# A change to a kernel

A Trainium2 kernel in raw Bass. Each change is traced through the code before it is run; then its result is given, and at the end why.

## The inputs

From the reference program:

~~~python
D_MODEL = 1024
BATCH = 1
SEQ = 1024
DEPTH = 1
CHUNK = 64
D_MLSTM = D_MODEL // 2
D_POOL = D_MODEL - D_MLSTM
N_HEADS = 4
HEAD_DIM = D_MLSTM // N_HEADS
CONV_WIDTH = 4
POOL_WINDOWS = (2, 4, 8, 16)
N_POOL_GROUPS = len(POOL_WINDOWS)
POOL_GROUP_DIM = D_POOL // N_POOL_GROUPS
N_EXPERT_GROUPS = 4
EXPERTS_PER_GROUP = 8
N_EXPERTS = N_EXPERT_GROUPS * EXPERTS_PER_GROUP
TOP_K = 2
D_EXPERT = D_MODEL // 2
MOE_BLOCK = 128
EPS = 1e-6
COL_U = 0
COL_V = COL_U + D_MLSTM
COL_O = COL_V + D_MLSTM
COL_I = COL_O + D_MLSTM
COL_F = COL_I + N_HEADS
COL_P = COL_F + N_HEADS
IN_COLS = COL_P + D_POOL
N_MIXERS = 3
N_HEADS_2 = 16
HEAD_DIM_2 = D_MODEL // N_HEADS_2
Q_BLOCK = 128
SG_CHUNK = 128
SG_WIDTH = D_MODEL
SG_GROUPS = 8
SG_GROUP_DIM = SG_WIDTH // SG_GROUPS
CONV_WIDTH_2 = 31
D_FF = 4 * D_MODEL
N_A = (DEPTH + 2) // N_MIXERS
N_B = (DEPTH + 1) // N_MIXERS
N_C = DEPTH // N_MIXERS
_drawn_inputs = setup_inputs
def setup_inputs(seed=0):
    out = dict(first_inputs(seed))
    for name, value in second_inputs(seed + 1).items():
        if name != "x":
            out[name + "_2"] = value
    return out
def setup_inputs(seed=0):
    import zlib
    import numpy as np
    out = dict(_drawn_inputs(seed))
    spreads = {}
    factors = {'b_igate': 200.0,
     'mlstm_norm_g': 3.845,
     'b_pool': 3.77,
     'b_router_group': 4.393,
     'b_router_expert': 4.141,
     'final_g': 2.733,
     'norm_mix_2': 7.982,
     'fox_q_norm_2': 8.0,
     'fox_k_norm_2': 8.0,
     'norm_mlp_2': 8.0}
    for name, (base, spread) in spreads.items():
        noise = np.random.default_rng([zlib.crc32(name.encode()), seed]).standard_normal(out[name].shape)
        drawn = base * np.exp(spread * noise) if base else spread * noise
        out[name] = jnp.asarray(drawn.astype(out[name].dtype))
    for name, factor in factors.items():
        out[name] = (out[name] * factor).astype(out[name].dtype)
    return out
~~~

## The kernel

This version passes the check below. Parts that the changes do not touch are left out, as marked.

~~~python
from contextlib import ExitStack
import concourse.bass as bass
from concourse import mybir
F32 = mybir.dt.float32
F32R = mybir.dt.float32r
I32 = mybir.dt.int32
U32 = mybir.dt.uint32
BF16 = mybir.dt.bfloat16
ALU = mybir.AluOpType
ACT = mybir.ActivationFunctionType
X = mybir.AxisListType.X
P = 128
S = 1024
D = 1024
TT = S // P
KT = D // P
# ... lines 17 to 24 left out
NE = 32
EG = 4
EPG = NE // EG
NG = EG + NE
DE = 512
JT = DE // P
MINB = S * 2 // P
MAXB = S * 2 // P + NE
# ... lines 33 to 38 left out
def build(nc, a, out):
    top = ExitStack()
    with top:
        def sbuf(ctx, name, shape, dt=F32):
            return ctx.enter_context(nc.sbuf_tensor(name, shape, dt))
        sems = []
        def phase(f, *more, free=True):
            def sem(name):
                sems.append(nc.alloc_semaphore(name))
                return sems[-1]
            f(nc, a, sbuf, sem, psum, bank, ident, ones, mhalf, mods, *more)
            if free:
                nc.clear_and_free_semaphores(sems)
                nc.all_engine_barrier()
                sems.clear()
        psum = top.enter_context(nc.psum_tensor("psum", [P, 8, HALF], F32))
        bank = [psum[:, i, :] for i in range(8)]
        ident = sbuf(top, "ident", [P, P])
        ones = sbuf(top, "ones", [P, P])
        mhalf = sbuf(top, "minus_half", [P, 1])
        mods = nc.dram_tensor("modulation_rows", [12, D], F32, kind="Internal").ap()
        normed_dram = nc.dram_tensor("normed_rows", [S, D], F32, kind="Internal").ap()
        moe_dram = nc.dram_tensor("expert_rows", [MAXB * P, D], F32, kind="Internal").ap()
        f_dram = nc.dram_tensor("log_forget_sums", [HF, S], F32, kind="Internal").ap()
        heads_dram = nc.dram_tensor("heads_outputs", [D, S], F32, kind="Internal").ap()
        rows_dram = (nc.dram_tensor("decay_rows", [TT, HM * P], F32, kind="Internal").ap(),
                     nc.dram_tensor("inter_rows", [TT, HM * P], F32, kind="Internal").ap(),
                     nc.dram_tensor("state_decays", [1, TT * HM], F32, kind="Internal").ap())
        x1_dram = nc.dram_tensor("first_residual", [S, D], F32, kind="Internal").ap()
        x2_dram = nc.dram_tensor("second_residual", [S, D], F32, kind="Internal").ap()
        x3_dram = nc.dram_tensor("third_residual", [S, D], F32, kind="Internal").ap()
        parts = nc.dram_tensor("hidden_parts", [7, FF // (4 * P), P, 2, HALF], F32, kind="Internal").ap()
        stored = nc.alloc_semaphore("heads_stored")
        gated = nc.alloc_semaphore("w_out_gated")
        arena = (nc.sbuf_base + 31) // 32 * 32
        def place(name, kb, shape, dt=F32):
            return nc.alloc_sbuf_tensor_at(name, shape, dt, offset=arena + kb * 1024)
        grow = place("fox_gate_row", 34, [P, D])
        o_ahead = [place(f"fox_out_o_{k}", kb, [P, D]) for k, kb in enumerate((70, 78, 38, 46, 54, 62, 86))]
        w_ahead = [place(f"fox_w_out_{k}", kb, [P, D]) for k, kb in enumerate((74, 82, 42, 50, 58, 66))]
        with ExitStack() as xs:
            chosen = (sbuf(xs, "group_logits", [P, TT, 8]), sbuf(xs, "group_max", [P, TT, 8]), sbuf(xs, "expert_max", [P, TT, 8]),
                      sbuf(xs, "expert_onehot", [P, 2, TT, NE], BF16), sbuf(xs, "membership", [P, TT, NE], BF16), sbuf(xs, "iota_32", [P, NE]))
            phase(mixer, x1_dram, normed_dram, moe_dram, rows_dram, chosen)
            late = sbuf(xs, "late_rows", [P, LATE])
            rows_i = sbuf(xs, "slot_rows", [P, 2, TT], I32)
            gate2 = sbuf(xs, "token_gates", [P, TT, 2])
            w_qkv = sbuf(xs, "w_qkv", [P, KT // 2, 3 * P])
            idb = sbuf(xs, "ident_bf16", [P, P], BF16)
            cm = sbuf(xs, "causal_bf16", [P, P], BF16)
            phase(moe, x1_dram, normed_dram, moe_dram, late, rows_i, gate2, w_qkv, idb, cm, chosen)
            phase(attention, x1_dram, moe_dram, x2_dram, f_dram, heads_dram, late, rows_i, gate2, w_qkv, idb, cm, stored, gated, grow, o_ahead, w_ahead, free=False)
        phase(fox_out_mlp, place, x2_dram, heads_dram, x3_dram, parts, stored, gated, grow, o_ahead, w_ahead, out)
def mixer(nc, a, sbuf, sem, psum, bank, ident, ones, mhalf, mods, x1_dram, normed_dram, moe_dram, rows_dram, chosen):
    w_in = a["w_in"][0]
    w_in_pk = w_in.rearrange("(p k) n -> p k n", k=KT)
    DM = HM * P
    decay_dram, inter_dram, aprev_dram = rows_dram
    gl8, gm8, em8, oh, mem, io = chosen
    with ExitStack() as ctx:
        ucT = sbuf(ctx, "ucT", [P, HM, S])
        sgo = sbuf(ctx, "sigmoid_oT", [P, HM, S])
        vaug = sbuf(ctx, "v_aug", [P, TT, HM, P + 1])
        yT = sbuf(ctx, "yT", [P, 2 * HM, S])
# ... lines 103 to 127 left out
        lg_row = sbuf(ctx, "router_logits", [P, NE])
# ... lines 129 to 152 left out
        s_x = [sem(f"y_x{n}") for n in range(4)]
# ... lines 154 to 186 left out
        o_wh, o_wl, o_yh, o_yl, o_ph, o_pl, o_pool, o_mm = [sem("o_" + n) for n in
            ("w_high", "w_low", "y_high", "y_low", "pool_high", "pool_low", "pool_used", "mm")]
        c_q, c_ut, c_qc, c_uw, c_qs, c_s, c_dl, c_de, c_st, c_n, c_u, c_state = [sem("r_" + n) for n in
# ... lines 190 to 199 left out
        place = {g: i + 1 for i, g in enumerate(groups)}
# ... lines 201 to 207 left out
        def turned(t):
            b = 4 + 2 * (t % 2)
            return psum[:, b:b + 2, :].rearrange("p b (k t) -> p (b k) t", t=P)
        def chunk(c):
            return slice(c * P, (c + 1) * P)
        num = psum[:, 3:5, 0:2 * (P + 1)].rearrange("p b (h e) -> p b h e", e=P + 1)
        def pairs(col):
            return col.rearrange("p (b h) -> p b h", h=2)
        with nc.Block() as block:
            @block.sync
            def _(sp):
# ... lines 219 to 222 left out
                def x_tile(t):
# ... lines 224 to 226 left out
                    sp.dma_start(xr[:, t % 4, :], a["x"][0, t * P:(t + 1) * P, :]).then_inc(s_x[t % 4], 16)
# ... lines 228 to 251 left out
                for l, c in enumerate((a["c"], a["c_2"])):
# ... lines 253 to 306 left out
                sp.dma_start(grow, mods[GATE_A:GATE_A + 1, :].to_broadcast([P, D])).then_inc(d_gate, 16)
# ... lines 308 to 312 left out
                sp.dma_start(shift2, mods[SHIFT_F:SHIFT_F + 1, :].to_broadcast([P, D])).then_inc(d_rows, 16)
# ... lines 314 to 319 left out
                sp.wait_ge(o_wl, 6)
                sp.dma_start(scale2, mods[SCALE_F:SCALE_F + 1, :].to_broadcast([P, D])).then_inc(d_rows, 16)
                sp.wait_ge(o_wg, 8)
                sp.dma_start(gain2, a["norm2_g"].to_broadcast([P, D])).then_inc(d_rows, 16)
                sp.wait_ge(o_wl, 8)
                x_again(0)
                for i in range(1, TT + 2):
                    if i >= 2:
                        sp.wait_ge(n_x1, i - 1)
                        sp.dma_start(x1_dram[(i - 2) * P:(i - 1) * P, :], xt[:, i % 2, :]).then_inc(d_x1[i % 2], 16)
                    if 1 <= i < TT - 1:
                        rows(i + 1)
                    if i >= 2:
                        sp.wait_ge(n_xn, i - 1)
                        sp.dma_start(normed_dram[(i - 2) * P:(i - 1) * P, :], xn[:, i % 2, :]).then_inc(d_xn[i % 2], 16)
                    if i < TT:
                        x_again(i)
                for u in range(2):
                    sp.wait_ge(d_x1[u], 16 * (TT // 2))
                    sp.wait_ge(d_xn[u], 16 * (TT // 2))
                sp.wait_ge(d_zero, 16 * TT)
            @block.gpsimd
            def _(pool):
                pool.memset(bt[:], 0.0).then_inc(z, 1)
                pool.memset(zrow[:], 0.0).then_inc(z, 1)
                pool.memset(ones[:], 1.0).then_inc(idm, 1)
                pool.memset(ident[:], 0.0).then_inc(idm, 1)
                pool.memset(mhalf[:], -0.5).then_inc(idm, 1)
                pool.memset(mprev[:], 0.0).then_inc(z, 1)
                pool.memset(gl8[:], NEG).then_inc(z, 1)
                pool.iota(io[:], [[1, NE]], base=0, channel_multiplier=0, allow_small_or_imprecise_dtypes=True).then_inc(z, 1)
                pool.iota(fix[:], [[0, HM], [1, 16]], base=1, channel_multiplier=0, allow_small_or_imprecise_dtypes=True).then_inc(z, 1)
                pool.wait_ge(idm, 3)
                pool.affine_select(out=ident[:], in_=ident[:], compare_op=ALU.not_equal, fill=1.0, base=0,
                                   pattern=[[-1, P]], channel_multiplier=1).then_inc(idm, 1)
                for t in range(TT):
# ... lines 356 to 358 left out
                    pool.tensor_tensor(stat[:, t, 1:2], stat[:, t, 0:1], mhalf[:], ALU.pow).then_inc(s_rs, 1)
# ... lines 360 to 418 left out
                for i in range(TT + 2):
# ... lines 420 to 422 left out
                    if n >= 0:
# ... lines 424 to 426 left out
                        pool.tensor_tensor(stat[:, n, 1:2], stat[:, n, 0:1], mhalf[:], ALU.pow).then_inc(n_rs, 1)
                    if i < TT:
# ... lines 429 to 435 left out
                        pool.tensor_tensor(cst[:, 4, :], cst[:, 3, :], mhalf[:].to_broadcast([P, HM]), ALU.pow).then_inc(c_rs, 1)
# ... lines 437 to 441 left out
            def _(act):
                act.dma_start(prow[0:16, :], a["conv_w"][0].rearrange("w (t p) -> (w t) p", p=P)).then_inc(par, 16)
                for n, name in enumerate(("conv_b", "mlstm_norm_g", "mlstm_skip", "b_pool", "pool_scale")):
# ... lines 445 to 447 left out
                loaded = [0, 0]
                def square(t):
                    act.wait_ge(s_x[t % 4], 16 * (t // 4 + 1))
# ... lines 451 to 456 left out
                def high(n):
                    loaded[n % 2] += 32 if tiles[n][0] == "g" else 16
                    act.wait_ge(wl[n % 2], loaded[n % 2])
# ... lines 460 to 483 left out
                def mod_row(b):
# ... lines 485 to 488 left out
                    act.activation(mrow, psum[0:1, 6:8, :].rearrange("p b n -> p (b n)"), ACT.Copy).then_inc(s_me, 1)
                    act.wait_ge(s_me, b + 1)
                    act.dma_start(mods[6 * l + q:6 * l + q + 1, :], mrow).then_inc(s_mw, 16)
# ... lines 492 to 501 left out
                act.activation(shift, psum[:, 0:2, :].rearrange("p b n -> p (b n)"), ACT.Copy).then_inc(s_shift, 1)
# ... lines 503 to 568 left out
                for i in range(TT + 2):
# ... lines 570 to 589 left out
                    if 1 <= i <= TT:
                        nb = (MAXB - MINB) // TT
                        at = (MINB + (i - 1) * nb) * P
                        act.dma_start(moe_dram[at:at + nb * P, :].rearrange("(b p) n -> p b n", p=P),
                                      zeros.unsqueeze(1).to_broadcast([P, nb, D])).then_inc(d_zero, 16)
# ... lines 595 to 609 left out
                    if i < TT:
                        act.wait_ge(c_rc, i + 1)
                        if i >= 1:
                            act.wait_ge(o_yl, i)
# ... lines 614 to 625 left out
            def _(dve):
# ... lines 627 to 667 left out
                def link(ins):
                    ins.then_inc(r_ch, 1)
                    links[0] += 1
                    dve.wait_ge(r_ch, links[0])
# ... lines 672 to 691 left out
                for j in range(KT // 2):
                    dve.tensor_scalar(qk[:, j, :], ones[:], csil[:, 0, 2 * j + 1:2 * j + 2], None, ALU.mult).then_inc(s_cb, 1)
# ... lines 694 to 707 left out
                dve.scalar_tensor_tensor(gain, psum[:, 2:4, :].rearrange("p b n -> p (b n)"), 1.0, spare[:, 3, :], ALU.add, ALU.mult).then_inc(s_gain, 1)
# ... lines 709 to 722 left out
                for g in range(HM):
                    dve.tensor_scalar(fix[:, g, :], fix[:, g, :], float(2 << g), 1.0, ALU.mult, ALU.max).then_inc(s_fix, 1)
# ... lines 725 to 770 left out
                for i in range(TT + 3):
                    y, n, lg = i - 1, i - 2, i - 3
                    b = n % 2
                    if 0 <= n < TT:
                        dve.wait_ge(o_mm, n + 1)
                        dve.wait_ge(d_x[b], 16 * (n // 2 + 1))
                        dve.tensor_tensor(xt[:, b, :], xt[:, b, :], psum[:, 5:7, :].rearrange("p b n -> p (b n)"), ALU.add).then_inc(n_x1, 1)
# ... lines 778 to 791 left out
                    if 1 <= i < TT:
                        dve.wait_ge(c_qc, i + 1)
                        dve.wait_ge(d_int, 16 * i)
                        if i >= 2:
                            dve.wait_ge(c_n, i)
# ... lines 797 to 801 left out
                    if i < TT:
                        dve.wait_ge(c_de, i + 1)
                        dve.wait_ge(c_s, i + 1)
                        if i >= 1:
                            dve.wait_ge(c_n, i)
                        dve.tensor_tensor(st, bank[2], de[i % 2], ALU.mult).then_inc(c_st, 1)
                    if 0 <= y < TT:
                        dve.wait_ge(o_yh, y + 1)
                        dve.tensor_tensor(yl[:, 0:HM, :], by_head(hn), yh[:, 0:HM, :].bitcast(F32), ALU.subtract).then_inc(o_yl, 1)
# ... lines 811 to 833 left out
                    if i < TT:
                        dve.wait_ge(o_ph, i + 1)
                        dve.tensor_tensor(yl[:, HM:KT, :], yT[:, HM:KT, chunk(i)], yh[:, HM:KT, :].bitcast(F32), ALU.subtract).then_inc(o_pl, 1)
                        dve.wait_ge(c_n, i + 1)
# ... lines 838 to 859 left out
                        dve.scalar_tensor_tensor(cst[:, 5, :], cst[:, 4, :], float(P) ** 0.5, cst[:, 1, :], ALU.mult, ALU.mult).then_inc(c_cf, 1)
# ... lines 861 to 866 left out
            def _(pe):
# ... lines 868 to 902 left out
                pe.transpose(bank[7][:, 0:36], prow, ident[0:36, 0:36]).then_inc(pc, 1)
# ... lines 904 to 935 left out
                for n in range(2, NT):
# ... lines 937 to 942 left out
                    for b in range(len(later)):
                        if summed_in[b] == n:
# ... lines 945 to 947 left out
                            for hf in range(2):
                                ins = pe.matmul(bank[6 + hf][0:1, :], ones[:, 0:1], acc[:, b % 2, hf * HALF:(hf + 1) * HALF], start=True, stop=True)
                            ins.then_inc(s_ms, 1)
                    if n == 2:
                        pe.wait_ge(s_wqk, 32)
                        for b, w in enumerate((wq, wk)):
                            for h in range(HM):
                                ins = pe.transpose(bank[4 + b][:, h * P:(h + 1) * P], w[:, h, :], ident[:])
# ... lines 956 to 961 left out
                    if n == first["p"]:
                        pe.wait_ge(r_exp, 2)
                        pe.wait_ge(s_qc, 3)
                        for t in range(TT):
                            ins = pe.transpose(bank[4 + t // 4][:, (t % 4) * P:(t % 4 + 1) * P], zrow[:, 0, chunk(t)], ident[:])
# ... lines 967 to 981 left out
                def turn_normed(n, g):
                    for k in range(4 * g, 4 * g + 4):
                        ins = pe.transpose(bank[7][:, (k % 4) * P:(k % 4 + 1) * P], xn[:, n % 2, k:D:KT], ident[:])
# ... lines 985 to 987 left out
                for i in range(TT + 3):
                    o, n, lg = i - 1, i - 2, i - 3
                    if i < TT:
# ... lines 991 to 997 left out
                        for h in range(HM):
                            ins = pe.transpose(bank[1][:, h * P:(h + 1) * P], ucT[:, h, chunk(i)], ident[:])
                        ins.then_inc(c_ut, 1)
                    if 0 <= o < TT:
                        pe.wait_ge(o_pl, o + 1)
# ... lines 1003 to 1015 left out
                    if 0 <= lg < TT:
# ... lines 1017 to 1021 left out
                        pe.matmul(bank[7][:, 0:NG], ones[0:1, :], br[:], start=False, stop=True).then_inc(n_lg, 1)
                    if 0 <= o < TT:
                        out_product((6, 7), o_pool)
                    if i < TT:
# ... lines 1026 to 1039 left out
                        ins.then_inc(c_n, 1)
# ... lines 1041 to 1049 left out
                    if 0 <= o < TT:
                        pe.wait_ge(o_yl, o + 1)
                        out_product((0, 1), None)
                    if 0 <= n < TT:
                        pe.wait_ge(n_ht, 2 * n + 1)
                        turn_normed(n, 1)
                    if 0 <= o < TT:
                        out_product((2, 3), o_mm)
                    if i < TT:
                        pe.wait_ge(c_hn, i + 1)
                        for h in range(HM):
                            ins = pe.transpose(bank[2][:, h * P:(h + 1) * P], hn[:, h * P:(h + 1) * P], ident[:])
                        ins.then_inc(c_h, 1)
def moe(nc, a, sbuf, sem, psum, bank, ident, ones, mhalf, mods, x1_dram, normed_dram, moe_dram, late, rows_i, gate2, w_qkv, idb, cm, chosen):
    gl8, gm8, em8, oh, mem, io = chosen
    with ExitStack() as ctx:
        slots = sbuf(ctx, "slots", [P, MAXB + 1], I32)
        bexp = sbuf(ctx, "block_expert", [1, MAXB], I32)
        npair = sbuf(ctx, "block_pairs", [1, 1], I32)
        WE = KT * DE
        raw = {m: sbuf(ctx, "w_" + m, [P, WE]) for m in ("gate", "up", "down")}
        ld = {m: sem("b_load_" + m) for m in raw}
        dram = {"gate": a["w_expert_gate"][0].rearrange("e (p k) n -> e p (k n)", k=KT),
                "up": a["w_expert_up"][0].rearrange("e (p k) n -> e p (k n)", k=KT),
                "down": a["w_expert_down"][0].rearrange("e (p j) n -> e p (j n)", j=JT)}
        def load(sp, kind, e):
            sp.dma_start(raw[kind][:], dram[kind][bass.ds(e, 1)].rearrange("o p n -> (o p) n")).then_inc(ld[kind], 16)
        with ExitStack() as c2:
            wh = sbuf(c2, "w_high", [P, 2, WE], F32R)
            wl = sbuf(c2, "w_low", [P, 2, WE], F32R)
            xg = sbuf(c2, "gathered", [P, 2, D])
            hTh = sbuf(c2, "block_hT_high", [P, KT, P], F32R)
            hTl = sbuf(c2, "block_hT_low", [P, KT, P], F32R)
            sg = sbuf(c2, "silu", [P, DE])
            gg = sbuf(c2, "gated", [P, DE])
            gTh = sbuf(c2, "gatedT_high", [P, JT, P], F32R)
            gTl = sbuf(c2, "gatedT_low", [P, JT, P], F32R)
# ... lines 1087 to 1099 left out
            onerow = sbuf(c2, "ones_row", [P, NE])
            cnt = sbuf(c2, "counts", [P, NE])
            rest = sbuf(c2, "count_rest", [P, NE])
            nb = sbuf(c2, "padded_counts", [P, NE])
            ends = sbuf(c2, "padded_ends", [P, NE])
            starts = sbuf(c2, "padded_starts", [P, NE])
            cmp_ = sbuf(c2, "block_compare", [P, NE])
# ... lines 1107 to 1109 left out
            rank = sbuf(c2, "rank_all", [P, TT, NE])
            t3 = sbuf(c2, "onehot_product", [P, 2, TT, NE])
# ... lines 1112 to 1117 left out
            turned = psum[:, 0:2, :].rearrange("p b n -> p (b n)")
# ... lines 1119 to 1126 left out
            grow = late[:, 0:D]
            w_pk = a["fox_w_in_2"][0].rearrange("(p k) n -> p k n", k=KT)
            s_x = [sem("b_gather0"), sem("b_gather1")]
# ... lines 1130 to 1132 left out
            HW_ = WE // 2
            def over(x, n):
                return x.unsqueeze(len(x.shape)).to_broadcast([*x.shape, n])
# ... lines 1136 to 1141 left out
            def over_blocks(eng, body):
                before_last = eng.value_load(npair[0:1, 0:1], min_val=MINB // 2 - 1, max_val=MAXB // 2 - 1)
# ... lines 1144 to 1149 left out
            def split_high(act, kind, n, s, par, halves=(0, 1)):
                act.wait_ge(ld[kind], n * 16 + 16)
                for c in halves:
                    if not isinstance(s, int) or s >= 2:
                        act.wait_ge(s_us, s * 2 + (c - 3))
                    half = slice(c * HW_, (c + 1) * HW_)
                    act.activation(wh[:, par, half], raw[kind][:, half], ACT.Copy).then_inc(s_wh, 1)
            def split_low(dve, kind, s, par, halves=(0, 1)):
                for c in halves:
                    dve.wait_ge(s_wh, s * 2 + (c + 1))
                    half = slice(c * HW_, (c + 1) * HW_)
                    dve.tensor_tensor(wl[:, par, half], raw[kind][:, half], wh[:, par, half].bitcast(F32), ALU.subtract).then_inc(s_wl, 1)
            with nc.Block() as block:
                @block.sync
                def _(sp):
                    sp.wait_ge(t_be, 1)
                    e0 = sp.value_load(bexp[0:1, 0:1], min_val=0, max_val=NE - 1)
                    load(sp, "gate", e0)
                    e1 = sp.value_load(bexp[0:1, 1:2], min_val=0, max_val=NE - 1)
                    sp.wait_ge(s_x[0], 16)
                    load(sp, "up", e0)
                    load(sp, "down", e0)
                    sp.wait_ge(t_np, 1)
                    for s, kind in enumerate(("gate", "up")):
                        sp.wait_ge(s_wl, 2 * s + 2)
                        load(sp, kind, e1)
                    for n, row in enumerate((mods[GATE_F:GATE_F + 1, :], a["final_g"].rearrange("(o n) -> o n", o=1), a["norm_mix_2"],
                                             mods[6 + SHIFT_A:7 + SHIFT_A, :], mods[6 + SCALE_A:7 + SCALE_A, :])):
                        sp.dma_start(late[:, n * D:(n + 1) * D], row.to_broadcast([P, D])).then_inc(t_gr, 16)
                    def expert(m):
                        return sp.value_load(bexp[0:1, bass.ds(m, 1)], min_val=0, max_val=NE - 1)
                    def follow(kinds, at, e_before, e_now):
                        with sp.If(e_now != e_before):
                            for kind in kinds:
                                sp.wait_ge(s_wl, at[kind] * 2 + 2)
                                sp.sem_inc(s_own2, 1)
                                load(sp, kind, e_now)
                        with sp.Else():
                            for kind in kinds:
                                sp.wait_ge(s_wl, at[kind] * 2 + 2)
                                sp.sem_inc(ld[kind], 16)
                    def loads(n, u, left):
                        if left >= 1:
                            e1 = expert(n + 1)
                            if left >= 2:
                                e2 = expert(n + 2)
                                follow(("gate", "up"), {"gate": gate_at(n + 1), "up": up_at(n + 1)}, e1, e2)
                                follow(("down",), {"down": down_at(n, left)}, expert(n), e1)
                            else:
                                sp.wait_ge(s_wl, gate_at(n + 1) * 2 + 2)
                                sp.sem_inc(s_own2, 1)
                                sp.dma_start(raw["gate"][:], dram["down"][bass.ds(e1, 1)].rearrange("o p n -> (o p) n")).then_inc(ld["gate"], 16)
                    over_blocks(sp, loads)
                    for g in range(3):
                        sp.dma_start(w_qkv[:, :, g * P:(g + 1) * P], w_pk[:, 0:4, g * D:g * D + P]).then_inc(t_wq, 16)
                    sp.wait_ge(t_fg, 2)
                    for t in range(2):
                        sp.dma_start(late[:, (4 + t) * D:(5 + t) * D], x1_dram[t * P:(t + 1) * P, :]).then_inc(t_x1, 16)
# ... lines 1208 to 1210 left out
                def _(pool):
# ... lines 1212 to 1226 left out
                    for m in range(3):
# ... lines 1228 to 1232 left out
                        pool.indirect_dma_start(xg[:, m % 2, :], None, normed_dram,
                                                bass.IndirectOffsetOnAxis(ap=idx[:, m % 2:m % 2 + 1], axis=0)).then_inc(s_x[m % 2], 16)
                    def gather(n, u, left):
                        if left >= 2:
                            v = 1 - u
                            pool.wait_ge(s_tr, n + 2)
                            pool.tensor_copy(idx[:, v:v + 1], slots[:, bass.ds(n + 3, 1)]).then_inc(s_ix, 1)
                            pool.wait_ge(s_ix, n + 4)
                            pool.sem_inc(s_own, 1)
                            pool.indirect_dma_start(xg[:, v, :], None, normed_dram,
                                                    bass.IndirectOffsetOnAxis(ap=idx[:, v:v + 1], axis=0)).then_inc(s_x[v], 16)
                    def evacuate(n, u, left):
# ... lines 1245 to 1247 left out
                        if left >= 2:
                            pool.wait_ge(s_out[u], n * 8 + (16 - 8 * u))
                            pool.wait_ge(s_om, n + 1)
                            pool.sem_inc(s_own, 1)
                            pool.dma_start(moe_dram[bass.ds(n * P, P), :], ob[:, u, :]).then_inc(s_out[u], 16)
# ... lines 1253 to 1255 left out
                    for u in range(2):
                        pool.dma_start(moe_dram[u * P:u * P + 1, :], x1_dram[0:1, :]).then_inc(s_out[u], 16)
                    pool.wait_ge(t_gr, 80)
                    pool.tensor_tensor(late[:, 4 * D:5 * D], late[:, 4 * D:5 * D], late[:, 2 * D:3 * D], ALU.mult).then_inc(t_fg, 1)
                    cf = late[:, 6 * D:6 * D + P]
                    pool.memset(cf, 0.0).then_inc(t_cz, 1)
                    pool.tensor_copy(idb[:], ident[:]).then_inc(t_cz, 1)
# ... lines 1263 to 1266 left out
                    pool.tensor_copy(cm[:], cf).then_inc(t_cz, 1)
                    pool.wait_ge(t_fg, 1)
                    pool.tensor_tensor(late[:, 2 * D:3 * D], late[:, 2 * D:3 * D], late[:, 4 * D:5 * D], ALU.add).then_inc(t_fg, 1)
                    n_pairs = over_blocks(pool, step)
                    for u in range(2):
                        pool.wait_ge(s_out[u], n_pairs * 16)
                        pool.sem_inc(s_own, 1)
                    pool.wait_ge(s_x[0], n_pairs * 16 + 16)
                    pool.sem_inc(s_own, 1)
                @block.tensor
                def _(pe):
                    pe.sem_inc(s_ob, 1)
                    def turn(u):
                        for k in range(KT):
                            ins = pe.transpose(bank[k // 4][:, (k % 4) * P:(k % 4 + 1) * P], xg[:, u, k:D:KT], ident[:])
# ... lines 1282 to 1290 left out
                    def turn_gated():
                        for j in range(JT):
                            ins = pe.transpose(bank[4][:, j * P:(j + 1) * P], gg[:, j:DE:JT], ident[:])
                        ins.then_inc(s_gt, 1)
                    pe.wait_ge(t_cm, 3)
                    for t in range(TT):
                        ins = pe.matmul(bank[1][:, 0:NE], onesb[:], mem[:, t, :], start=(t == 0), stop=(t == TT - 1))
                    ins.then_inc(t_rk, 1)
                    for t in range(TT):
                        for j in range(t + 1):
                            ins = pe.matmul(bank[0][:, t * NE:(t + 1) * NE], before[:] if j == t else onesb[:], mem[:, j, :],
# ... lines 1302 to 1304 left out
                    pe.transpose(bank[2][0:1, 0:P], bcol[:], ident[:]).then_inc(t_bt, 1)
# ... lines 1306 to 1313 left out
                    pe.wait_ge(s_x[0], 16)
# ... lines 1315 to 1318 left out
                    pe.wait_ge(s_x[1], 16)
# ... lines 1320 to 1323 left out
                    def products(n, u, left):
# ... lines 1325 to 1329 left out
                        if left >= 2:
                            pe.wait_ge(s_x[u], n * 8 + (32 - 8 * u))
# ... lines 1332 to 1334 left out
                        w = (wh[:, u].rearrange("p (j n) -> p j n", j=JT), wl[:, u].rearrange("p (j n) -> p j n", j=JT))
                        for j in range(JT):
                            if j % 2 == 0:
                                pe.wait_ge(s_wl, down_at(n, left) * 2 + (j // 2 + 1))
                            for hf in range(2):
                                at = slice(hf * HALF, (hf + 1) * HALF)
                                ins = split_mm(pe, bank[5 + hf], (gTh[:, j, :], gTl[:, j, :]), (w[0][:, j, at], w[1][:, j, at]), j == 0, j == JT - 1)
# ... lines 1342 to 1348 left out
                def _(act):
                    def high_h(m):
                        act.wait_ge(s_tr, m + 1)
                        if not isinstance(m, int) or m >= 1:
                            act.wait_ge(s_hl, m)
                        act.activation(hTh[:].rearrange("p k t -> p (k t)"), turned, ACT.Copy).then_inc(s_hh, 1)
                    act.wait_ge(t_go, 2)
                    act.activation(gex[:], gex[:], ACT.Exp).then_inc(t_ex, 1)
                    act.activation(ed[:], ed[:], ACT.Exp).then_inc(t_ex, 1)
                    split_high(act, "gate", 0, 0, 0)
                    high_h(0)
                    split_high(act, "up", 0, 1, 1)
                    act.wait_ge(s_us, 2)
                    act.activation(sg[:], bank[2], ACT.Silu).then_inc(s_sg, 1)
                    high_h(1)
                    split_high(act, "gate", 1, 2, 0)
                    act.wait_ge(t_np, 1)
                    def step(n, u, left):
                        if left >= 1:
                            split_high(act, "up", n + 1, up_at(n + 1), 1 - u)
                        act.wait_ge(s_gt, n + 1)
                        act.activation(gTh[:], bank[4].rearrange("p (j t) -> p j t", t=P), ACT.Copy).then_inc(s_gh, 1)
                        if left >= 1:
                            split_high(act, "down", n, down_at(n, left), u)
# ... lines 1373 to 1376 left out
                        if left >= 2:
                            split_high(act, "gate", n + 2, gate_at(n + 2), 1 - u, (0,))
                            high_h(n + 2)
                            split_high(act, "gate", n + 2, gate_at(n + 2), 1 - u, (1,))
                        if left == 1:
                            split_high(act, "gate", n + 2, down_at(n + 1, 0), 1 - u)
# ... lines 1383 to 1387 left out
                        if left == 0:
                            act.wait_ge(s_om, n)
                            act.sem_inc(s_own2, 1)
                            act.dma_start(moe_dram[bass.ds(n * P - P, P), :], ob[:, 1 - u, :]).then_inc(s_last, 16)
                            act.wait_ge(s_ob, n + 2)
                            act.sem_inc(s_own2, 1)
                            act.dma_start(moe_dram[bass.ds(n * P, P), :], ob[:, u, :]).then_inc(s_last, 16)
# ... lines 1395 to 1397 left out
                def _(dve):
# ... lines 1399 to 1407 left out
                    def link(ins):
                        ins.then_inc(t_ch, 1)
                        ch[0] += 1
                        dve.wait_ge(t_ch, ch[0])
                    dve.tensor_tensor(gex[:], gl8[:, :, 0:EG], over(gm8[:, :, 0], EG), ALU.subtract).then_inc(t_go, 1)
                    dve.tensor_tensor(ed[:], em8[:, :, 1], em8[:, :, 0], ALU.subtract).then_inc(t_go, 1)
                    dve.wait_ge(t_c, 7)
                    dve.wait_ge(t_rk, 1)
                    link(dve.tensor_copy(cnt[:], bank[1][:, 0:NE]))
                    link(dve.tensor_scalar(rest[:], cnt[:], 1.0 / P, 0.5 - 0.5 / P, ALU.mult, ALU.add))
                    link(dve.tensor_scalar(rest[:], rest[:], WHOLE, None, ALU.add))
                    link(dve.tensor_scalar(nb[:], rest[:], WHOLE, float(P), ALU.subtract, ALU.mult))
                    link(dve.tensor_tensor_scan(ends[:], onerow[:], nb[:], 0.0, ALU.mult, ALU.add))
                    link(dve.tensor_scalar(cmp_[:], ends[:], part[:], None, ALU.is_le))
                    link(dve.tensor_reduce(bcol[:], cmp_[:], X, ALU.add))
                    dve.tensor_scalar(bcol[:], bcol[:], float(NE - 1), None, ALU.min).then_inc(t_bt, 1)
                    link(dve.tensor_tensor(starts[:], ends[:], nb[:], ALU.subtract))
                    dve.wait_ge(t_rk, 2)
                    link(dve.tensor_tensor(rank[:], bank[0][:, 0:TT * NE].rearrange("p (t e) -> p t e", e=NE), starts[:].unsqueeze(1).to_broadcast([P, TT, NE]), ALU.add))
                    dve.wait_ge(t_bt, 2)
                    dve.tensor_copy(bexp[:], bank[2][0:1, 0:MAXB]).then_inc(t_be, 1)
                    link(dve.tensor_tensor(t3[:], oh[:], rank[:].unsqueeze(1).to_broadcast([P, 2, TT, NE]), ALU.mult))
                    link(dve.tensor_reduce(row[:], t3[:], X, ALU.add))
                    link(dve.tensor_scalar(blk[:], row[:], 1.0 / P, 0.5 / P - 0.5, ALU.mult, ALU.add))
                    link(dve.tensor_scalar(blk[:], blk[:], WHOLE, None, ALU.add))
                    link(dve.tensor_scalar(blk[:], blk[:], WHOLE, float(P), ALU.subtract, ALU.mult))
# ... lines 1434 to 1440 left out
                    link(dve.tensor_scalar(pf[:], iop[:], ends[0:1, NE - 1:NE], None, ALU.is_lt))
                    link(dve.tensor_reduce(pn[:], pf[:], X, ALU.add))
                    link(dve.tensor_scalar(pn[:], pn[:], -1.0, None, ALU.add))
                    dve.tensor_copy(npair[:], pn[:]).then_inc(t_np, 1)
                    dve.tensor_copy(rows_i[:], row[:]).then_inc(t_ch, 1)
                    dve.wait_ge(t_st, 1)
                    dve.tensor_copy(slots[:, 0:MAXB], bank[3][:, 0:MAXB]).then_inc(t_sl, 1)
                    ch[0] += 1
                    dve.wait_ge(t_ex, 2)
                    link(dve.tensor_reduce(gs[:], gex[:], X, ALU.add))
                    link(dve.tensor_scalar(er[:], ed[:], 1.0, None, ALU.add))
                    link(dve.tensor_tensor(er[:], er[:], gs[:], ALU.mult))
                    link(dve.reciprocal(gate2[:, :, 0], er[:]))
                    link(dve.tensor_tensor(gate2[:, :, 1], gate2[:, :, 0], ed[:], ALU.mult))
                    split_low(dve, "gate", 0, 0)
                    low_h(0)
                    split_low(dve, "up", 1, 1)
                    gated(0, 1)
                    low_h(1)
                    split_low(dve, "gate", 2, 0)
                    def step(n, u, left):
                        if left >= 1:
                            split_low(dve, "up", up_at(n + 1), 1 - u)
                        if left == 0:
                            split_low(dve, "gate", down_at(n, left), u)
                        dve.wait_ge(s_gh, n + 1)
                        dve.tensor_tensor(gTl[:], bank[4].rearrange("p (j t) -> p j t", t=P), gTh[:].bitcast(F32), ALU.subtract).then_inc(s_gl, 1)
                        if left >= 1:
                            split_low(dve, "down", down_at(n, left), u)
                        if left >= 1:
                            gated(n + 1, up_at(n + 1))
                        if left >= 2:
                            split_low(dve, "gate", gate_at(n + 2), 1 - u, (0,))
                            low_h(n + 2)
                            split_low(dve, "gate", gate_at(n + 2), 1 - u, (1,))
                        if left == 0:
# ... lines 1477 to 1479 left out
                            dve.tensor_tensor(ob[:, u, :], psum[:, 5:7, :].rearrange("p b n -> p (b n)"), grow, ALU.mult).then_inc(s_ob, 1)
# ... lines 1481 to 1486 left out
def attention(nc, a, sbuf, sem, psum, bank, ident, ones, mhalf, mods, x1_dram, moe_dram, x2_dram, f_dram, o_dram, late, rows_i, gate2, w, idb, cm, s_st, s_wg, grow, o_ahead, w_ahead):
    w_pk = a["fox_w_in_2"][0].rearrange("(p k) n -> p k n", k=KT)
    w_out = a["fox_w_out_2"][0]
    with ExitStack() as outer:
        hTh = sbuf(outer, "fox_hT_high", [P, KT, S], F32R)
        hTl = sbuf(outer, "fox_hT_low", [P, KT, S], F32R)
        with ExitStack() as c2:
# ... lines 1494 to 1513 left out
            F = late[:, 0:2 * S].rearrange("p (h s) -> p h s", h=2)
            pe_ = late[:, 2 * S:2 * S + 11 * P]
            po_ = late[:, 2 * S + 11 * P:2 * S + 26 * P]
            o = late[:, 2 * S + 26 * P:3 * S + 26 * P]
# ... lines 1518 to 1532 left out
            final, fgain, fshift = [late[:, n * D:(n + 1) * D] for n in range(1, 4)]
            xr = (late[:, 4 * D:5 * D], late[:, 5 * D:6 * D], x3rd[:])
# ... lines 1535 to 1537 left out
            s_g = [[sem(f"j_gather{k}{u}") for u in range(2)] for k in range(2)]
# ... lines 1539 to 1543 left out
            turned = [psum[:, b:b + 2, :].rearrange("p b (k t) -> p (b k) t", t=P) for b in (0, 2)]
# ... lines 1545 to 1579 left out
            with nc.Block() as block:
                @block.sync
                def _(sp):
# ... lines 1583 to 1592 left out
                    def residual(t):
                        if t >= 3:
                            sp.wait_ge(s_tr, t - 2)
                        sp.dma_start(xr[t % 3], x1_dram[t * P:(t + 1) * P, :]).then_inc(s_x1[t % 3], 16)
# ... lines 1597 to 1608 left out
                    for k in range(2):
                        sp.wait_ge(s_g[k][0], 16)
# ... lines 1611 to 1614 left out
                    for r in range(2):
                        for n, name in enumerate(("fox_q_norm_2", "fox_k_norm_2")):
# ... lines 1617 to 1635 left out
                    for i in range(PAIRS):
# ... lines 1637 to 1642 left out
                        if i == PAIRS - 1:
                            sp.wait_ge(s_pj, 2 * NT)
                            sp.dma_start(grow[:], mods[6 + GATE_A:7 + GATE_A, :].to_broadcast([P, D])).then_inc(s_wa, 16)
# ... lines 1646 to 1650 left out
                        sp.wait_ge(s_o, 8 * i + 8)
                        sp.dma_start(o_dram[i * P:(i + 1) * P, :], o[:]).then_inc(s_st, 16)
                    sp.wait_ge(s_ah, 112)
                @block.gpsimd
                def _(pool):
                    def gather(t):
                        if t >= 2:
                            pool.wait_ge(s_x2, t - 1)
                        for k, r in enumerate((r0, r1)):
                            pool.indirect_dma_start(r[:, t % 2, :], None, moe_dram,
                                                    bass.IndirectOffsetOnAxis(ap=rows_i[:, k, t:t + 1], axis=0)).then_inc(s_g[k][t % 2], 16)
                    def rstd(t):
                        pool.wait_ge(s_sq2, t + 1)
                        pool.tensor_scalar(stat[:, t, 2:3], stat[:, t, 0:1], EPS, EPS * EPS, ALU.mult, ALU.add).then_inc(s_v1, 1)
                        pool.tensor_scalar(stat[:, t, 0:1], stat[:, t, 0:1], 1.0, EPS, ALU.mult, ALU.add).then_inc(s_v1, 1)
                        pool.wait_ge(s_v1, 2 * t + 2)
                        pool.tensor_tensor(stat[:, t, 1:2], stat[:, t, 1:2], stat[:, t, 2:3], ALU.add).then_inc(s_v2, 1)
                        pool.wait_ge(s_v2, t + 1)
                        pool.tensor_tensor(stat[:, t, 2:4], stat[:, t, 0:2], mhalf[:].to_broadcast([P, 2]), ALU.pow).then_inc(s_rt, 1)
                    def root(m):
# ... lines 1671 to 1675 left out
                        pool.tensor_tensor(ss[:, m % 2, :], ss[:, m % 2, :], mhalf[:].to_broadcast([P, 8]), ALU.pow).then_inc(s_rq, 1)
# ... lines 1677 to 1713 left out
                def _(pe):
                    def turn_rows(t):
# ... lines 1716 to 1718 left out
                        for k in range(KT):
                            ins = pe.transpose(turned[t % 2][:, k, :], xr[t % 3][:, k:D:KT], ident[:])
                        ins.then_inc(s_tr, 1)
                    def turn_forget(c):
# ... lines 1723 to 1725 left out
                        for t in range(4):
                            ins = pe.transpose(bank[7][0:HF, t * P:(t + 1) * P], lz[:, 4 * c + t, :], ident[:])
# ... lines 1728 to 1746 left out
                    def logits(n, u):
# ... lines 1748 to 1765 left out
                        pe.matmul(bank[b + c // HALF][:, m - P:m], idb[:], cm[:], start=False, stop=True).then_inc(s_lg, 1)
                    def turn_probs(n, b):
# ... lines 1768 to 1776 left out
                        for s in (2 * b, 2 * b + 1):
                            for u in range(2):
# ... lines 1779 to 1781 left out
                                ins = pe.transpose(bank[5 + z % 2][:, at:at + P], probs(n, u)[:, s * P:(s + 1) * P], ident[:])
# ... lines 1783 to 2247 left out
                def _(dve):
# ... lines 2249 to 2333 left out
                    def first_result(t):
                        dve.wait_ge(s_g[0][t % 2], 16 * (t // 2) + 16)
                        if t >= 2:
                            dve.wait_ge(s_x1[t % 3], 16 * ((t + 1) // 3))
                        dve.scalar_tensor_tensor(xr[t % 3], r0[:, t % 2, :], gate2[:, t, 0:1], xr[t % 3], ALU.mult, ALU.add).then_inc(s_mg, 1)
                    def second_result(t):
                        dve.wait_ge(s_g[1][t % 2], 16 * (t // 2) + 16)
                        dve.wait_ge(s_mg, t + 1)
                        dve.scalar_tensor_tensor(xr[t % 3], r1[:, t % 2, :], gate2[:, t, 1:2], xr[t % 3], ALU.mult, ALU.add).then_inc(s_x2, 1)
# ... lines 2343 to 2659 left out
def fox_out_mlp(nc, a, sbuf, sem, psum, bank, ident, ones, mhalf, mods, place, x2_dram, o_dram, x3_dram, parts, s_st, s_wg, grow, o_ahead, w_ahead, out):
# ... lines 2661 to 2718 left out
    s_x, s_xst = [[sem(f"p_x_{n}{i}") for i in range(4)] for n in ("load", "store")]
# ... lines 2720 to 2760 left out
        before = [b for b in range(c) if bank_of(b) == bank_of(c)]
        return before[-1] if before else None
    def unit_before(i):
        before = [b for b in range(i) if unit_bank[b] == unit_bank[i]]
# ... lines 2765 to 2769 left out
        if kind in ("t1", "t2", "t4"):
# ... lines 2771 to 2823 left out
    with nc.Block() as block:
        @block.sync
        def _(sp):
            def load_x(t):
                sp.dma_start(xr[x_of(t)][:], x2_dram[t * P:(t + 1) * P, :]).then_inc(s_x[x_of(t)], 16)
# ... lines 2829 to 2894 left out
            sp.dma_start(scale[:], mods[6 + SCALE_F:7 + SCALE_F, :].to_broadcast([P, D])).then_inc(s_row, 16)
            sp.wait_ge(s_ol, 7)
            sp.dma_start(shift[:], mods[6 + SHIFT_F:7 + SHIFT_F, :].to_broadcast([P, D])).then_inc(s_row, 16)
# ... lines 2898 to 2938 left out
            sp.dma_start(frow[:], mods[6 + GATE_F:7 + GATE_F, :].to_broadcast([P, D])).then_inc(q_row, 16)
# ... lines 2940 to 2963 left out
        def _(pool):
            def rstd(t):
# ... lines 2966 to 2968 left out
                pool.tensor_tensor(stat[:, t, 1:2], stat[:, t, 0:1], mhalf[:], ALU.pow).then_inc(n_rs, 1)
# ... lines 2970 to 3385 left out
        def _(dve):
# ... lines 3387 to 3399 left out
            def add_mix(t):
                dve.wait_ge(s_x[x_of(t)], 16 * sum(x_of(b) == x_of(t) for b in range(t + 1)))
# ... lines 3402 to 3703 left out
~~~

## The check

Each version is built for the chip and then run in the instruction-level simulator with its race detector on. The run must end, and the outputs must be finite and agree with the reference within bounds. A version can fail by a data race, a semaphore race, a deadlock, NaN or inf, wrong values, a read of memory that it has not written, or a refusal by the build. The simulator fills memory that was never written with NaN and refuses most reads of bytes that still belong to an earlier tile.

## Change 1, to the kernel above

~~~diff
--- before.py
+++ after.py
@@ -1658,7 +1658,7 @@
                             pool.wait_ge(s_x2, t - 1)
                         for k, r in enumerate((r0, r1)):
                             pool.indirect_dma_start(r[:, t % 2, :], None, moe_dram,
-                                                    bass.IndirectOffsetOnAxis(ap=rows_i[:, k, t:t + 1], axis=0)).then_inc(s_g[k][t % 2], 16)
+                                                    bass.IndirectOffsetOnAxis(ap=rows_i[:, k, t:t + 1], axis=0), compute_op=ALU.add).then_inc(s_g[k][t % 2], 16)
                     def rstd(t):
                         pool.wait_ge(s_sq2, t + 1)
                         pool.tensor_scalar(stat[:, t, 2:3], stat[:, t, 0:1], EPS, EPS * EPS, ALU.mult, ALU.add).then_inc(s_v1, 1)
~~~

### Trace

1. One hunk, inside `gather(t)` in the attention phase's gpsimd block. The indirect DMA from `moe_dram` into `r[:, t % 2, :]` (r is `r0` for k=0, `r1` for k=1) gains `compute_op=ALU.add`. The index column `rows_i[:, k, t:t + 1]`, the semaphore `s_g[k][t % 2]` and its increment of 16 stay as they were.

2. Legality of the operand. The transfer is issued from `pool`, so it is a software-generated DMA. The Trainium skill's DMA page ties per-element accumulate to exactly that path, issued from GpSimd. Both sides appear to be float32: `moe_dram` is declared F32, and `sbuf` defaults to F32; the allocation of `r0` and `r1` is in lines left out. The op is ADD, which the inline collective-compute unit performs. No cast and no transpose is involved. On the printed facts the build has no ground to refuse it.

3. What the instruction now computes. Before, the destination received `moe_dram[row]`. Now it receives `r[:, t % 2, :] + moe_dram[row]`. The destination has become an input, so each slot's prior content matters.

4. First trips, t = 0 and t = 1. `if t >= 2` skips the wait, so the gathers for t=0 go into slot 0 of `r0` and `r1`, and those for t=1 into slot 1. Who wrote those four slots earlier? In the printed lines the readers are `first_result` (`r0[:, t % 2, :]` as in0) and `second_result` (`r1[:, t % 2, :]`), and the only printed writer is the gather. No memset of `r0` or `r1` is printed; lines 1494 to 1513 and 1518 to 1532 hold the allocations and cannot be read. The passing version overwrote the whole `[P, D]` slot, so it had no need of a zero fill.

5. What bytes lie there at t=0? The attention phase opens its own `ExitStack` after moe's stack has closed, so its buffers can reuse space in which moe kept `raw`, `wh`, `wl`, `xg` and others. The slots then hold either bytes never written (NaN in the simulator) or leftovers of an earlier phase. These are raw Bass tensors, and address reuse across contexts is ordinary here. Which moe tensor lies under `r0` cannot be told from the printed lines. Leftover finite weights are of modest size, while leftover activations could be larger.

6. Later trips, t = 2 to 7. `pool.wait_ge(s_x2, t - 1)` holds the gather for t=2 until `s_x2` is 1, that is, until `second_result(0)` has finished. Since `second_result(0)` waits on `s_mg` ≥ 1, `first_result(0)` is done too. Neither reader changes `r0` or `r1`; both write `xr[t % 3]`. At t=2, slot 0 still holds the t=0 rows (plus any residue), and the gather adds the t=2 rows on top. At t=6, slot 0 holds the sum of the rows for t = 0, 2, 4, 6. At t=7, slot 1 holds those for t = 1, 3, 5, 7.

7. Effect on values. `first_result(2)` multiplies the sum by `gate2[:, 2, 0:1]` and adds it to the residual. Expert rows of token tile 0 thus enter tile 2, and so on for six of the eight tiles. Even with zero slots at the start, x2 is wrong for rows 256 to 1023, by whole expert outputs, which carry the GATE_F row from `ob`. These are feature-sized terms of the residual stream that feeds attention and the output.

8. Does a race arise from the added read of the destination? Same-slot gathers two trips apart are ordered: `first_result(t-2)` and `second_result(t-2)` between them wait on `s_g` for both k before `s_x2` is raised, and pool waits on that. `r0` and `r1` are separate names. Prior moe accesses end at the block boundary and `nc.all_engine_barrier()`. The skill warns that an accumulate beside another access of the same bytes loses writes; the waits keep such accesses apart. The duplicate-index warning concerns scatter; here each partition is named once. Counts: `s_g[0][0]` is waited at 16·(t // 2)+16, giving 16 at t=0 and 64 at t=6, unchanged. No race and no deadlock follows.

9. NaN or wrong values? NaN needs the first slots to cover bytes nobody wrote, or leftovers whose bit patterns are NaN as float32. The mixer and moe phases fill most of SBUF: moe's `raw`, `wh` and `wl` alone take 48 + 64 KiB per partition, and mixer ran before in the same area. So finite residue is the likelier state, though a never-written gap would turn the forecast to a read of unwritten memory. The stale sum of step 6 is certain whatever the residue.

10. Forecast: the build accepts the accumulate, ordering holds, and the run ends with finite but wrong outputs, because each gather adds onto its slot's old rows. The unseen initial content of `r0` and `r1` leaves an unwritten read or NaN as the second possibility.

Verdict before the run: it gives wrong values (chance of passing: 3 in 100).

### Result

The version read memory that it had not written, or went out of bounds.

~~~text
RuntimeError: Attempt to read data for sbuf tensor result0 (id: 136) accessed memory that's potentially conflicting with
  - block_out (line 43, 
~~~

## Trying a fix

Steps 4 and 5 found it: the first accumulate reads an unprepared slot. `result0` (id 136) is likely `r0`; line 43 belongs to `block_out`, likely moe's `ob`, where the message is cut. Every gather needs zeroed slots, since step 6's sums would remain after a single initial zeroing.

~~~diff
--- before.py
+++ after.py
@@ -1537,4 +1537,5 @@
             s_xn, s_sh, s_tr, s_hh, s_hl, s_xo, s_kz = [sem("j_" + n) for n in ("normed", "shifted", "turned", "high", "low", "out", "zeroed")]
             s_g = [[sem(f"j_gather{k}{u}") for u in range(2)] for k in range(2)]
+            s_gzero = sem("j_gather_zero")
             s_x1 = [sem(f"j_x1_{u}") for u in range(3)]
             s_xs = [sem("j_store0"), sem("j_store1")]
@@ -1657,4 +1658,7 @@
                         if t >= 2:
                             pool.wait_ge(s_x2, t - 1)
+                        for r in (r0, r1):
+                            pool.memset(r[:, t % 2, :], 0.0).then_inc(s_gzero, 1)
+                        pool.wait_ge(s_gzero, 2 * t + 2)
                         for k, r in enumerate((r0, r1)):
                             pool.indirect_dma_start(r[:, t % 2, :], None, moe_dram,
~~~

Both slots are zeroed after `s_x2` releases their readers, and the wait for 2 * t + 2 completes both memsets before either accumulate. Each sum is then zero plus the expert row, so stale bytes and old rows vanish. The new risks are one more semaphore, whose total cannot be counted from printed lines, and the count's assumption that `gather` is called in ascending t. Both look modest. Chance of passing: 87 in 100.

The patched version passed the check.

The run confirms that zeroing both slots before every `gather` satisfies the check; nothing was run on a chip. It does not test whether one initial zeroing would leave step 6's sums. The patch cures the fault and keeps `compute_op=ALU.add`, though onto zeros it yields what an overwrite would. The k = 0 transfer now also waits for the `r1` memset. The names `r0` and `ob`, and the ascending order of t, were guesses at left-out lines.

## Why change 1 failed

The deciding rule is the check's own: the simulator refuses most reads of bytes that still belong to an earlier tile, this one among them. Before the change the gather only overwrote its slot, so what lay there did not matter.

A chip would be harmed too: by the rule on the Trainium skill's DMA page that an accumulate reads its destination, it would add leftover bytes at t = 0 and 1, then older rows from t = 2 on.

The trace in hindsight. Steps 4 and 5 reached the read. Step 9 went wrong with "So finite residue is the likelier state". It assumed that finite leftovers are readable and that only a never-written gap would fail as an unwritten read. By the check's text the leftover branch of step 5 leads to a refusal whatever the values.

Step 10 then ranked the stale sum first. Its forecast that "the run ends with finite but wrong outputs" was false, and so was the verdict's "wrong values": the run stopped at the read. Step 6 itself puts it at t = 2, whereas the forbidden read comes at t = 0 or 1, before any result can be compared.

The second fault, old rows added for t = 2 to 7, is real by the code, but no run showed it by itself. The patched version lacks it, since each gather adds onto a freshly zeroed slot.

To carry over. When a transfer changes from overwriting to accumulating, find who filled each destination slot before its first use; where nothing has written the slot since its own tensor was allocated, this check fails the version, even if an earlier tensor left finite values there.
